# A change to a kernel

A Trainium2 kernel in raw Bass. Each change is traced through the code before it is run; then its result is given, and at the end why.

## The inputs

From the reference program:

~~~python
D_MODEL = 1024
BATCH = 1
SEQ = 256
DEPTH = 1
NSA_HEADS = 8
NSA_KV_GROUPS = 2
NSA_HPG = NSA_HEADS // NSA_KV_GROUPS
NSA_HEAD_DIM = 64
CMP_LEN = 32
CMP_STRIDE = 16
CMP_HIDDEN = 256
SEL_BLOCK = 64
SEL_TOP_N = 16
N_LOCAL_SEL = 2
WINDOW = 512
Q_BLOCK = 128
RET_HEADS = 4
RET_QK_DIM = 128
RET_V_DIM = 256
RET_CHUNK = 128
ROPE_BASE = 10000.0
REL_BUCKETS = 32
REL_MAX_DIST = 128
N_GROUPS = 4
EXPERTS_PER_GROUP = 8
N_EXPERTS = N_GROUPS * EXPERTS_PER_GROUP
EXPERT_TOP_K = 2
EXPERT_FF = 256
EPS = 1e-6
NSA_Q_W = NSA_HEADS * NSA_HEAD_DIM
NSA_KV_W = NSA_KV_GROUPS * NSA_HEAD_DIM
RET_QK_W = RET_HEADS * RET_QK_DIM
RET_V_W = RET_HEADS * RET_V_DIM
SPLITS = (NSA_Q_W, 6 * NSA_KV_W, 3 * NSA_HEADS, RET_QK_W, RET_QK_W, RET_V_W, RET_V_W, D_MODEL, D_MODEL)
IN_PROJ_W = NSA_Q_W + 6 * NSA_KV_W + 3 * NSA_HEADS + 2 * RET_QK_W + 2 * RET_V_W + 2 * D_MODEL
kernel_name = 'hybrid_nsa_retention_hmoe_block'
_drawn_inputs = setup_inputs
def setup_inputs(seed: int = 0) -> dict:
    key = jax.random.key(seed)
    ks = jax.random.split(key, 24)
    f32 = jnp.float32
    def nrm(k, shape, scale):
        return jax.random.normal(k, shape, f32) * scale
    D = D_MODEL
    return {
        'x': nrm(ks[0], (BATCH, SEQ, D), 1.0),
        'rel_bias': nrm(ks[1], (REL_BUCKETS, NSA_HEADS), 0.5),
        'norm_mix': 1.0 + nrm(ks[2], (DEPTH, D), 0.01),
        'w_in': nrm(ks[3], (DEPTH, D, IN_PROJ_W), D ** -0.5),
        'cmp_pos_k': nrm(ks[4], (DEPTH, CMP_LEN, NSA_HEAD_DIM), 0.1),
        'cmp_k_w1': nrm(ks[5], (DEPTH, CMP_LEN * NSA_HEAD_DIM, CMP_HIDDEN), (CMP_LEN * NSA_HEAD_DIM) ** -0.5),
        'cmp_k_w2': nrm(ks[6], (DEPTH, CMP_HIDDEN, NSA_HEAD_DIM), CMP_HIDDEN ** -0.5),
        'cmp_pos_v': nrm(ks[7], (DEPTH, CMP_LEN, NSA_HEAD_DIM), 0.1),
        'cmp_v_w1': nrm(ks[8], (DEPTH, CMP_LEN * NSA_HEAD_DIM, CMP_HIDDEN), (CMP_LEN * NSA_HEAD_DIM) ** -0.5),
        'cmp_v_w2': nrm(ks[9], (DEPTH, CMP_HIDDEN, NSA_HEAD_DIM), CMP_HIDDEN ** -0.5),
        'ret_norm': 1.0 + nrm(ks[10], (DEPTH, RET_V_W), 0.01),
        'w_nsa_up': nrm(ks[11], (DEPTH, NSA_Q_W, D), NSA_Q_W ** -0.5),
        'w_ret_up': nrm(ks[12], (DEPTH, RET_V_W, D), RET_V_W ** -0.5),
        'w_out': nrm(ks[13], (DEPTH, D, D), D ** -0.5),
        'norm_ffn': 1.0 + nrm(ks[14], (DEPTH, D), 0.01),
        'w_router_group': nrm(ks[15], (DEPTH, D, N_GROUPS), D ** -0.5),
        'b_router_group': nrm(ks[16], (DEPTH, N_GROUPS), 0.01),
        'w_router_expert': nrm(ks[17], (DEPTH, D, N_EXPERTS), D ** -0.5),
        'b_router_expert': nrm(ks[18], (DEPTH, N_EXPERTS), 0.01),
        'moe_w_gate': nrm(ks[19], (DEPTH, N_EXPERTS, D, EXPERT_FF), D ** -0.5),
        'moe_w_up': nrm(ks[20], (DEPTH, N_EXPERTS, D, EXPERT_FF), D ** -0.5),
        'moe_w_down': nrm(ks[21], (DEPTH, N_EXPERTS, EXPERT_FF, D), EXPERT_FF ** -0.5),
        'norm_final': 1.0 + nrm(ks[22], (D,), 0.01),
    }
def setup_inputs(seed=0):
    import zlib
    import numpy as np
    out = dict(_drawn_inputs(seed))
    spreads = {}
    factors = {'norm_mix': 3.205,
     'cmp_pos_k': 23.311,
     'ret_norm': 37.26,
     'b_router_group': 40.152,
     'b_router_expert': 32.336,
     'norm_final': 180.055,
     'cmp_pos_v': 63.527,
     'norm_ffn': 8.0}
    for name, (base, spread) in spreads.items():
        noise = np.random.default_rng([zlib.crc32(name.encode()), seed]).standard_normal(out[name].shape)
        drawn = base * np.exp(spread * noise) if base else spread * noise
        out[name] = jnp.asarray(drawn.astype(out[name].dtype))
    for name, factor in factors.items():
        out[name] = (out[name] * factor).astype(out[name].dtype)
    return out
~~~

## The kernel

This version passes the check below. Parts that the changes do not touch are left out, as marked.

~~~python
from contextlib import ExitStack
import numpy as np
import concourse.bass as bass
from concourse import mybir
F32 = mybir.dt.float32
U32 = mybir.dt.uint32
ALU = mybir.AluOpType
ACT = mybir.ActivationFunctionType
AX = mybir.AxisListType.X
P = 128
D, S = 1024, 256
KT = D // P
TT = S // P
HEADS, GROUPS, HD = 8, 2, 64
# ... lines 15 to 20 left out
NG, EPG, NE, FF = 4, 8, 32, 256
# ... lines 22 to 24 left out
NB = NE // BE
ROUNDS = S // C
NVEC = 3 * KT + CMP_LEN
# ... lines 28 to 30 left out
SLOT = KT * 512
# ... lines 32 to 41 left out
def shape_tables():
# ... lines 43 to 48 left out
    ident = np.eye(P, dtype=np.float32)
# ... lines 50 to 63 left out
    io = np.broadcast_to(np.arange(NE, dtype=np.float32), (P, NE))
    tri = (np.arange(P)[:, None] < np.arange(P)[None, :]).astype(np.float32) + np.float32(MEMBER) * np.eye(P, dtype=np.float32)
    fold = np.tile(np.eye(C, dtype=np.float32), (P // C, 1))
    packed = np.concatenate([ident, mc, hm, io, rot, dec, tri, fold, io + np.float32(MEMBER)], 1)
    return dict(buckets=buckets, packed=np.ascontiguousarray(packed))
C_ID = 0
# ... lines 70 to 72 left out
C_ROT = C_IO + NE
# ... lines 74 to 78 left out
BLOCKS = ["qr", "kv0", "kv1", "q", "kr", "w1k", "w1v", "vr0", "vr1", "gr0", "gr1",
          "ga0", "ga1", "gb0", "gb1", "upn", "upr0", "upr1", "out0"]
JOBS = (["qr0", "R", "qr1", "btab"]
        + ["kvcT", "ksT", "vs", "kwT", "vwg", "qT0", "qT1"]
        + ["S0.0", "S0.1", "S1.0", "S1.1", "kr0", "kr1", "S0.2", "S0.3", "S1.2", "S1.3", "hpk", "vrX", "hpv", "hidk"]
        + ["PT0.0", "PT0.1", "vrV", "hidv", "PT1.0", "PT1.1", "vrZ", "vrW", "PT2.0", "PT2.1", "PT3.0", "PT3.1", "cmpkv", ("ScT", 0), "Sc"]
        + ["S0.4", "S0.5", "S1.4", "S1.5", "grX", "grV", "S0.6", "S0.7", "S1.6", "S1.7", "grZ", "PcT", "PV0", "PV1", None]
        + ["PT4.0", "PT4.1", "PT5.0", "PT5.1", "grW", None, None, None, "PV2"]
        + ["PT6.0", "PT6.1", "PT7.0", "PT7.1", "gaX", "gaV", "PV3", "ST0", "ST1", "ST2", "ST3", "gaZ", "gaW", "Y00", "Y01"]
# ... lines 88 to 100 stand in the diff
SEG_BANK0 = dict(first=len(BATCH_C) % 4, body=0, last=0)
SEG_N = {s: [sum((i + SEG_BANK0[s]) % 4 == b for i in range(len(js))) for b in range(4)] for s, js in SEG.items()}
ROUND_N = [SEG_N["first"][b] + (NB - 1) * SEG_N["body"][b] + SEG_N["last"][b] for b in range(4)]
NBANK = 8
PLACE = {}
# ... lines 106 to 120 left out
BLOCK_COLS = {b: 280 * KT if b == "kv1" else 512 * KT for b in BLOCKS + ["out1"]}
DENSE = {b: (sum(list(BLOCK_COLS.values())[:i]), n) for i, (b, n) in enumerate(BLOCK_COLS.items())}
LAST_USE = dict(kv0="vs", kv1="vwg", q="qT1", qr="qr1", kr="kr1", w1k="hpk", w1v="hpv", vr0="vrW", vr1="vrW",
                gr0="grW", gr1="grW", ga0="gaW", ga1="gaW", gb0="gbW", gb1="gbW")
def build(nc, a, out):
    with ExitStack() as ctx:
        def sb(name, shape, dt=F32):
            return ctx.enter_context(nc.sbuf_tensor(name, shape, dt))
        def sem(name):
            return ctx.enter_context(nc.semaphore(name))
        bank = [ctx.enter_context(nc.psum_tensor(f"bank{i}", [P, 512], F32)) for i in range(NBANK)]
# ... lines 132 to 135 left out
        def is_full(job):
            b, n = PLACE[job]
            return full[b], n + 1
        def is_emptied(job):
            b, n = PLACE[job]
            return emptied[b], n + 1
# ... lines 142 to 149 left out
        hT = pair_a[:, 0:2048].rearrange("p (k t) -> p k t", k=KT)
# ... lines 151 to 156 left out
        def early_small(rows, *shape):
            n = int(np.prod(shape))
            v = early[0:rows, early_at[0]:early_at[0] + n]
# ... lines 160 to 166 left out
        Tb_all = sb("Tb", [P, KT + HEADS * S])
        Tb = Tb_all[:, KT:KT + HEADS * S]
        norm_cols = Tb_all[:, 0:KT]
# ... lines 170 to 200 left out
        st = sb("st", [P, 256])
        mneg = early_small(P, TT, HEADS, 2)
        mx = early_small(P, TT, HEADS, 2)
        sums = early_small(P, TT, HEADS, 2)
        coef = early_small(P, TT, HEADS, 2)
        wr = sb("wr", [P, KT, NG + NE])
        rbias = sb("rbias", [P, NG + NE])
        comb = sb("comb", [P, TT, NE])
        comb1 = sb("member", [P, TT, NE])
        ones = sb("ones", [P, P])
        posm = sb("posm", [P, TT, NE])
        selection = sb("selection", [P, 768])
        nround = sb("nround", [P, 16])
        nround_i = sb("nround_i", [P, 1], mybir.dt.int32)
        rt = sb("rt", [P, TT, 128])
        ri = sb("ri", [P, TT, 16], U32)
        nffn = cst[:, C_ROT:C_ROT + D]
        rtmp = yaT[:, 0:2, :].rearrange("p a t -> p (a t)")
        bdram = nc.dram_tensor("bias_rows", (HEADS, P, 384), F32, kind="Internal").ap()
        ident = cst[:, C_ID:C_ID + P]
        maskc = cst[:, C_MC:C_MC + TT * NC16].rearrange("p (t c) -> p t c", t=TT)
        headmask = cst[:, C_HM:C_HM + HEADS]
        tri = cst[:, C_TRI:C_TRI + P]
        fold = cst[:, C_FOLD:C_FOLD + C]
        iota = cst[:, C_IO:C_IO + NE]
# ... lines 226 to 230 left out
        yrT = Tb[:, :].rearrange("p (k t) -> p k t", k=KT)
# ... lines 232 to 239 left out
        m0 = nsa[:, 0:3072]
        hg = m0[:, 0:1024].rearrange("p (k s) -> p k s", k=KT)
        hid_e = wr[:, :, :].rearrange("p k n -> p (k n)")[:, 0:FF]
        selG = selection[:, 0:256].rearrange("p (t e s) -> p t e s", t=TT, e=BE)
# ... lines 244 to 249 stand in the diff
        h2T = nsa[:, 0:1024].rearrange("p (k t) -> p k t", k=KT)
        xe = Tb[:, :].rearrange("p (t d) -> p t d", t=TT)
        final = pair_a[:, 0:2048].rearrange("p (t d) -> p t d", t=TT)
        squared = pair_a[:, 2048:4096].rearrange("p (t d) -> p t d", t=TT)
        xw = Tb[:, :].rearrange("p (k t) -> p k t", k=KT)
# ... lines 255 to 257 left out
        s_cst, s_cst2, s_relone, s_vec, s_tab, s_small, s_rw, s_nf = (sem(n) for n in
# ... lines 259 to 278 left out
        s_mrg = sem("merged_ready")
        s_rm, s_ra, s_re = sem("router_maxima"), sem("router_args"), sem("router_exps")
        s_gu = [sem(f"gate_up_loaded{i}") for i in range(7)]
        s_dw_once = sem("first_down_half_loaded")
        s_dw = [[sem(f"down_half{h}_loaded{i}") for i in range(n)] for h, n in enumerate((11, 10))]
        s_used, s_first_step = sem("gate_up_pieces_used"), sem("last_piece_first_step_loaded")
        s_out1 = sem("out1_loaded")
        s_sq, s_xn, s_xr, s_w = sem("squares_summed"), sem("x_normed"), sem("expert_input_done"), sem("selection_weights_ready")
        s_wr = sem("router_weights_scaled")
        s_nffn, s_nr = sem("ffn_norm_loaded"), sem("rounds_ready")
        s_sel, s_tanh = sem("selection_ready"), sem("expert_tanh")
        s_shift = sem("slots_shifted")
        s_hch = sem("expert_vector_chain")
        s_P1, s_P6, s_P7 = sem("first_product"), sem("sixth_product"), sem("seventh_product")
        s_P1_kept, s_P6_read, s_P7_read = sem("first_product_kept"), sem("sixth_product_read"), sem("seventh_product_read")
        s_T1, s_T2, s_T3, s_T4 = (sem(f"weight_sum{i}") for i in range(1, 5))
        s_swished = sem("gate_quarter_swished")
# ... lines 296 to 301 left out
        def slot(block):
            if block == "out1":
# ... lines 304 to 306 left out
        def loaded(block):
            if block == "out1":
# ... lines 309 to 313 left out
        def cols(block, n):
            return slot(block)[:, 0:KT * n].rearrange("p (k n) -> p k n", k=KT)
# ... lines 316 to 334 left out
        def piece_ready(piece):
            return is_emptied(piece)
# ... lines 337 to 349 left out
        def loads_before(homes, home, r, once=0):
            return len(range(home + once, NE, homes)) + (r - 1) * NB
# ... lines 352 to 387 left out
        def _(sp):
            def load(bi):
                b = BLOCKS[bi]
                if bi >= NSLOT:
                    sp.wait_ge(*is_full(LAST_USE[BLOCKS[bi - NSLOT]]))
                sp.dma_start(slot(b)[:, 0:DENSE[b][1]], dense(b)).then_inc(loaded(b)[0], 16)
            for i, ks in enumerate(FIRST):
# ... lines 395 to 397 left out
                w = slice(KT + ks[0] * S if i else 0, KT + (ks[-1] + 1) * S)
                sp.dma_start(Tb_all[:, w], a["xT"][:, w]).then_inc(s_xT[i], 16)
            sp.dma_start(cst[:, 0:C_MC], a["packed"][:, 0:C_MC]).then_inc(s_cst, 16)
# ... lines 401 to 405 left out
            def expert(v, j, e):
                return v[j:NE - BE + j + 1][bass.ds(e, 1)].rearrange("e p n -> (e p) n")
# ... lines 408 to 413 left out
            def gu_half(e, k):
                w = slice(k * 2 * D, (k + 1) * 2 * D)
# ... lines 416 to 426 left out
            sp.wait_ge(*is_full("PV3"))
            first_dw(2)
            first_dw(8)
            sp.wait_ge(*is_full("Y11"))
            first_dw(3)
            sp.wait_ge(s_y, TT)
            sp.dma_start(slot("out1"), dense("out1")).then_inc(s_out1, 16)
            load(BLOCKS.index("upr1"))
            load(BLOCKS.index("out0"))
# ... lines 436 to 439 left out
            sp.wait_ge(*is_full("yrT3"))
            first_gu(0)
            vec(nffn, a["norm_ffn"][0], s_nffn)
            sp.wait_ge(*is_full("unW"))
# ... lines 444 to 450 left out
            sp.wait_ge(*is_full("urW"))
# ... lines 452 to 454 left out
            sp.wait_ge(*is_full("mT10"))
            sp.wait_ge(*is_full("mT11"))
            first_dw(10, (0,))
            sp.wait_ge(*is_full("out1"))
            first_dw(9, (0,))
            sp.wait_ge(*is_full("out2"))
# ... lines 461 to 463 left out
            sp.wait_ge(*is_full("out3"))
            gu_half(5, 0)
            sp.wait_ge(*is_full("out4"))
# ... lines 467 to 481 left out
            def reload_dw(b):
                for h in range(2):
                    sp.wait_ge(*step_full("body", f"O{h}.c", 0, b - 2))
                    last = (b - 2) * BE + NDW[h]
                    first, end = min(last, (NB - 1) * BE if b == NB - 1 else NE), min(last + BE, (NB - 1) * BE if b < NB - 1 else NE)
                    for e in range(max(first, NDW[h] + DOWN_ONCE[h]), end):
                        round_dw(h, e)
            def first_round():
# ... lines 490 to 494 left out
                for b in range(3, NB):
                    for j in range(BE - 1 if b == NB - 1 else BE):
                        reload_gu(b * BE + j)
                    if b == NB - 1:
                        e = NE - 1
                        sp.wait_ge(*piece_used(0, (e - NGU) // BE, (e - NGU) % BE))
                        home, source = GU[e % NGU].rearrange("p k j n -> p (k j n)"), expert(gate_up_v, BE - 1, NE - BE)
# ... lines 502 to 530 left out
        def _(pool):
            pool.memset(st[:, 250:251], -0.5).then_inc(s_ms, 1)
            pool.memset(ones[:, :], 1.0).then_inc(s_ones, 1)
            pool.wait_ge(s_ms, 1)
            def rstd(n, col):
                pool.wait_ge(s_rs, n)
                pool.tensor_tensor(st[:, col + 32:col + 34], st[:, col:col + 2],
                                   st[:, 250:251].broadcast_to((P, 2)), ALU.pow).then_inc(s_rstd, 1)
            pool.memset(relb[:, :], 1.0).then_inc(s_relone, 1)
            pool.memset(X[:, :, :, :], 0.0)
            pool.memset(Xb[:, :, :, :, :], 0.0)
            pool.memset(Kc[:, :, :, :], 0.0)
            pool.memset(rt[:, :, :], -3e38)
            pool.memset(Pc[:, :, :, :], NEG).then_inc(s_ms, 1)
            pool.wait_ge(s_tab, 32)
            pool.tensor_copy(relb_rep, relb.unsqueeze(2).broadcast_to((BUCKETS + 1, HEADS, P // HEADS))).then_inc(s_rep, 1)
            rstd(1, 0)
            pool.wait_ge(*is_emptied("kvcT"))
            pool.wait_ge(s_vec, 16)
            for i in range(2):
                for g in range(GROUPS):
                    win = X[:, i, g, :].rearrange("p (c u two) -> p u c two", u=8, two=2)
                    for hi in range(2):
                        ins = pool.tensor_tensor(Xb[:, i, 8 * hi:8 * hi + 8, g, 0:NCMP], win[:, :, hi:hi + NCMP, 0],
                                                 vecT[:, 24 + 16 * i + 8 * hi:32 + 16 * i + 8 * hi].unsqueeze(2).broadcast_to((P, 8, NCMP)), ALU.add)
# ... lines 556 to 561 left out
            pool.wait_ge(*is_emptied("hidk"))
            pool.wait_ge(*is_emptied("hidv"))
            link(pool.tensor_tensor(hid2[:, :], hid[:, :], hid[:, :], ALU.mult))
            link(pool.tensor_scalar(hid2[:, :], hid2[:, :], 0.044715, 1.0, ALU.mult, ALU.add))
            pool.tensor_tensor(hid2[:, :], hid2[:, :], hid[:, :], ALU.mult).then_inc(s_garg, 1)
            pool.wait_ge(s_th, 1)
            link(pool.tensor_scalar(hid2[:, :], hid2[:, :], 1.0, 1.0, ALU.mult, ALU.add))
# ... lines 569 to 581 left out
            def router_rstd(t):
                pool.wait_ge(s_rs, 6 + t)
                pool.tensor_tensor(st[:, 36 + t:37 + t], st[:, 4 + t:5 + t], st[:, 250:251], ALU.pow).then_inc(s_rstd, 1)
            pool.wait_ge(s_nffn, 16)
            weighted("out0")
            weighted("out1")
            router_rstd(0)
            weighted("out2")
            weighted("out3")
            weighted("out4")
            router_rstd(1)
            for t in range(TT):
                pool.wait_ge(s_rs, 8 + t)
                pool.tensor_tensor(st[:, 38 + t:39 + t], st[:, 6 + t:7 + t], st[:, 250:251], ALU.pow).then_inc(s_rstd, 1)
        @block.tensor
        def _(pe):
            def begin(job):
                b, n = PLACE[job]
                if n > 0:
                    pe.wait_ge(emptied[b], n)
                return bank[b]
            def done(job, ins):
                ins.then_inc(full[PLACE[job][0]], 1)
            def have(*jobs):
                for j in jobs:
                    pe.wait_ge(*is_emptied(j))
            def mm(o, l, r, s, e):
                return nc.tensor.matmul(o, l, r, start=s, stop=e)
            def features(job, block, c0s, n=512):
                o = begin(job)
                pe.wait_ge(*loaded(block))
                for i, c0 in enumerate(c0s):
                    for k in range(KT):
                        ins = mm(o[:, i * S:(i + 1) * S], cols(block, n)[:, k, c0:c0 + P], hT[:, k, :], k == 0, k == KT - 1)
                done(job, ins)
            def tokens(job, block, ts, c0, w, n=512, h=hT):
                o = begin(job)
                pe.wait_ge(*loaded(block))
                for i, t in enumerate(ts):
                    for k in range(KT):
                        ins = mm(o[:, i * w:(i + 1) * w], h[:, k, t * P:(t + 1) * P], cols(block, n)[:, k, c0:c0 + w],
                                 k == 0, k == KT - 1)
# ... lines 624 to 629 left out
            def transposes(job, srcs):
                o = begin(job)
                for i, s in enumerate(srcs):
                    ins = nc.tensor.transpose(o[:, i * P:(i + 1) * P], s, ident)
                done(job, ins)
            def scores(t, pr):
# ... lines 636 to 638 left out
                for b in range(2):
                    for i in range(2):
                        rows = slice(i * HD, (i + 1) * HD)
                        ins = mm(os[i][:, b * S:b * S + w], qT[rows, pr, t * P:(t + 1) * P],
                                 Kd[rows, pr // 2, b * S:b * S + w], True, True)
# ... lines 644 to 651 left out
            def attend(pr):
                j = f"PV{pr}"
                have(*[f"PT{2 * pr + i}.{b}" for i in range(2) for b in range(2)])
# ... lines 655 to 667 left out
            def attend_blocks():
                have("PcT")
                for pr in range(PAIRS):
                    j, rows = f"PV{pr}", slice(pr * 2 * NC16, (pr + 1) * 2 * NC16)
                    o = begin(j) if pr >= 2 else ps(j)
                    ins = accumulate(o[:, 0:S], Vc[rows, 2 * pr:2 * pr + 2, :].rearrange("p h d -> p (h d)"), PcT[rows, :], pr >= 2, pr < 2)
# ... lines 674 to 677 left out
            for i in range(WARM):
                mm(o1[:, 0:P], ones[:, :], ones[:, :], True, True)
            def raw_queries(k):
                pe.wait_ge(s_xw, k + 1)
                for i, o in enumerate((o0, o1)):
                    for j in range(2):
                        h = 2 * i + j
                        ins = nc.tensor.matmul(o[:, j * S:(j + 1) * S], cols("qr", 512)[:, k, h * P:(h + 1) * P], xw[:, k, :],
                                               start=k == 0 and j == 0, stop=k == KT - 1, skip_group_check=True)
                    if k == KT - 1:
                        done(f"qr{i}", ins)
            for i, ks in enumerate(FIRST):
                pe.wait_ge(s_first[i], 16)
                for k in ks:
                    if k < KT - 1:
# ... lines 693 to 695 left out
            for t in range(TT):
                pe.wait_ge(s_diag, t + 1)
                ins = mm(o[:, t * P:(t + 1) * P], ones[:, :], diag[:, t * P:(t + 1) * P], True, True)
            done("R", ins)
            raw_queries(KT - 1)
# ... lines 701 to 831 left out
            for h in range(RH):
                o = begin(f"ST{h}")
                mm(o[:, 0:S], qkT[:, 1, h, 0:P], qkT[:, 0, h, :], True, True)
                done(f"ST{h}", mm(o[:, S:384], qkT[:, 1, h, P:S], qkT[:, 0, h, P:S], True, True))
# ... lines 836 to 843 left out
            def retain(t, hp):
                j = f"Y{t}{hp}"
                o = begin(j)
                for i in range(2):
                    h = 2 * hp + i
                    oo = o[:, i * RV:(i + 1) * RV]
                    ins = mm(oo, STs[:, h, t * P:(t + 1) * P], vr[:, 0, h * RV:(h + 1) * RV], True, t == 0)
                    if t == 1:
                        ins = mm(oo, STs[:, h, S:384], vr[:, 1, h * RV:(h + 1) * RV], False, True)
                done(j, ins)
            have(*[f"ST{h}" for h in range(RH)])
            have("vrX", "vrW")
# ... lines 856 to 885 left out
            have(*[f"PV{i}" for i in range(4)])
# ... lines 887 to 911 left out
            have(*[f"yrT{i}" for i in range(4)])
# ... lines 913 to 927 left out
            uW = begin("urW")
# ... lines 929 to 942 left out
            def output(o, t, kh, c0, c1):
                if c0 < 512:
                    w = cols("out0", 512)[:, 4 * kh:4 * kh + 4, c0:c1]
                    return product(o[:, 0:c1 - c0], mergedT[t][kh], w, kh == 0, kh == 1)
                w = slot("out1").rearrange("p (a k n) -> p k a n", a=2, k=KT)[:, 4 * kh:4 * kh + 4]
# ... lines 948 to 950 left out
            o0 = begin("out0")
            have("mT00")
            pe.wait_ge(*loaded("out0"))
# ... lines 954 to 956 left out
            done("urW", product(uW[:, :], r22, u21, False, True))
            merged_transposes(1, 1, 3)
            have("mT01")
            done("out0", output(o0, 0, 1, 0, 512))
            o1 = begin("out1")
            pe.wait_ge(*loaded("out1"))
# ... lines 963 to 968 left out
                transposes(j, [x[:, t, k * P:(k + 1) * P] for k in range(k0, k1)])
            def route(t, ks):
                o = begin(f"route{t}") if ks[0] == 0 else ps(f"route{t}")
                for k in ks:
# ... lines 973 to 978 stand in the diff
                    pe.wait_ge(s_member, 1)
                    mm(o[:, 0:NE], ones[:, :], comb1[:, 0, :], True, False)
                pe.wait_ge(s_M, t + 1)
                for i in range(2):
                    ins = mm(o[:, 0:NE], tri, onehot[:, t, i, :], i == 0 and t == 0, i == 1)
                done(f"pos{t}", ins)
            def counts():
                o = begin("counts")
                pe.wait_ge(s_member, 2)
                for t in range(TT):
                    ins = mm(o[:, 0:NE], ones[:, :], comb1[:, t, :], t == 0, t == 1)
                done("counts", ins)
            stream_transposes("x2T00")
            done("out1", output(o1, 0, 1, 512, D))
            o2 = begin("out2")
            have("mT10")
            output(o2, 1, 0, 0, 512)
            stream_transposes("x2T01")
            have("mT11")
# ... lines 998 to 1006 stand in the diff
            output(o4, 1, 0, 768, D)
            places(0)
            stream_transposes("x2T11")
            done("out4", output(o4, 1, 1, 768, D))
            have("x2T10")
            route(1, range(4))
            stream_transposes("x2T12")
            have("x2T11")
            route(1, range(4, 6))
            have("x2T12")
            route(1, range(6, KT))
            def add(q, l, r, s, e, w=512):
                return nc.tensor.matmul(bank[4 + q][:, 0:w], l, r, start=s, stop=e, skip_group_check=True)
            def steps(seg, r, b, weights):
# ... lines 1021 to 1069 left out
                def weight_transposes(n):
                    pe.wait_ge(s_w, n + 1)
                    o = start(f"WT.c")
                    for t in range(TT):
                        ins = nc.tensor.transpose(o[:, t * P:(t + 1) * P], selW[:, t, :, :].rearrange("p e s -> p (e s)"), ident)
                    end(f"WT.c", ins)
                def gate_up():
                    o = start("GU.c")
                    for i in range(PIECES_GU):
# ... lines 1079 to 1092 left out
                        for k in range(2):
                            if halved:
                                pe.wait_ge(*(wait if k else (s_first_step, 16)))
                            for j in range(BE):
                                ins = mm(o[j * C:(j + 1) * C, :], hg[:, 2 * i + k, j * C:(j + 1) * C], w[:, k, j, :],
# ... lines 1098 to 1103 left out
                def turn_hidden():
                    out("GU.c")
                    o = start("HT.c")
                    for f in range(2):
                        ins = nc.tensor.transpose(o[:, f * P:(f + 1) * P], hid_e[:, f * P:(f + 1) * P], ident)
                    end("HT.c", ins)
                def down(h):
# ... lines 1111 to 1113 left out
                    for f in range(2):
                        for j in range(BE):
                            ins = mm(o[j * C:(j + 1) * C, :], hide[:, f, j * C:(j + 1) * C],
                                     weights[j][1][h][:, f, :], f == 0, f == 1)
                    end(f"O{h}.c", ins)
                def combine(h):
                    out(f"O{h}.c")
                    for t in range(TT):
                        ins = add(2 * t + h, selWT[:, t * P:(t + 1) * P], o_sb[:, h, :], False, False)
# ... lines 1123 to 1126 left out
                if seg == "last":
                    pe.wait_ge(s_nf, 16)
                    for h in range(2):
                        o = start(f"NF{h}.c")
                        end(f"NF{h}.c", mm(o[:, :], ones[0:1, :], nf[0:1, h * 512:(h + 1) * 512], True, True))
# ... lines 1132 to 1146 left out
                def final_sums(q, ts=range(TT)):
                    w = slice(q % 2 * 256, q % 2 * 256 + 256)
# ... lines 1149 to 1154 left out
                def down_piece(q, f, o):
# ... lines 1156 to 1158 left out
                    for j in range(BE):
                        ins = mm(o[j * C:(j + 1) * C, 0:256], hide[:, f, j * C:(j + 1) * C], w[:, j, :], f == 0, f == 1)
# ... lines 1161 to 1206 left out
        def _(act):
            def take(job):
                act.wait_ge(*is_full(job))
                return ps(job)
            def freed(job, ins):
                ins.then_inc(emptied[PLACE[job][0]], 1)
            def copy(job, dst, src, scale=1.0):
                freed(job, nc.scalar.activation(dst, src, ACT.Copy, scale=scale))
# ... lines 1215 to 1223 left out
            copy("btab", etab[:, :], o[:, 0:384])
            act.wait_ge(*is_emptied("btab"))
# ... lines 1226 to 1229 left out
            copy("vs", vsel[:, :, :], o[:, 0:2 * P].rearrange("p (t d) -> p t d", t=TT))
            act.wait_ge(*is_emptied("R"))
# ... lines 1232 to 1236 left out
            copy("vwg", vwin[:, :, :], o[:, 0:304].rearrange("p (t d) -> p t d", t=TT))
            act.wait_ge(*is_emptied("vwg"))
            nc.scalar.activation(sg[:, :, :], vwin[:, :, P:P + 24], ACT.Tanh, scale=0.5).then_inc(s_sg, 1)
            act.wait_ge(s_ms, 2)
            for i, nm in enumerate(("cmp_k_w2", "cmp_v_w2")):
                act.dma_start(w2[:, i, :, :], a[nm][0].rearrange("(k p) d -> p k d", p=P)).then_inc(s_small, 16)
            for i in range(2):
                o = take(f"qT{i}")
                copy(f"qT{i}", qT[:, 2 * i:2 * i + 2, :], o[:, :].rearrange("p (a t) -> p a t", a=2), HD ** -0.5)
            act.dma_start(wr[:, :, NE:NE + NG], a["w_router_group"][0].rearrange("(k p) g -> p k g", p=P)).then_inc(s_rw, 16)
            act.dma_start(wr[:, :, 0:NE], a["w_router_expert"][0].rearrange("(k p) g -> p k g", p=P)).then_inc(s_rw, 16)
            act.dma_start(rbias[:, NE:NE + NG], a["b_router_group"].broadcast_to((P, NG))).then_inc(s_rw, 16)
            act.dma_start(rbias[:, 0:NE], a["b_router_expert"].broadcast_to((P, NE))).then_inc(s_rw, 16)
# ... lines 1250 to 1257 left out
            def probs_out(h):
                for b in range(2):
# ... lines 1260 to 1262 left out
                    copy(f"PT{h}.{b}", PT[:, h % 4, b, :], o[:, 0:384])
            def swish(t, n):
# ... lines 1265 to 1267 left out
                else:
                    act.wait_ge(*{(0, 1): (s_P6_read, NTH["gr"]), (1, 1): (s_P7_read, NTH["gr"]), (1, 0): is_emptied("grW")}[t, n])
                    src = y[:, t, n * 512:(n + 1) * 512]
                nc.scalar.activation(dst, src, ACT.Tanh, scale=0.5).then_inc(s_gt, 1)
            def keep_first(group):
                act.wait_ge(s_P1, NTH[group])
                nc.scalar.activation(results(group)[2], ps(f"{group}X")[:, :], ACT.Copy).then_inc(s_P1_kept, 1)
            exps(0)
            exps(1)
            def hidden_part(i):
                o = take("hp" + "kv"[i])
                copy("hp" + "kv"[i], hpart[:, i, :], o[:, 0:CMP_HID])
# ... lines 1280 to 1283 left out
            copy("hidk", hid[:, 0:64], o[:, 0:64])
# ... lines 1285 to 1287 left out
            copy("vrX", vr[:, 0, 0:512], o[:, :])
            probs_out(0)
            o = take("hidv")
            copy("hidv", hid[:, 64:128], o[:, 0:64])
# ... lines 1292 to 1298 left out
            for g in range(GROUPS):
                for r in range(2):
                    nc.scalar.activation(Kc[r * HD:(r + 1) * HD, g, r, :], o[r * HD:(r + 1) * HD, g * 16:(g + 1) * 16],
                                         ACT.Copy, scale=0.5).then_inc(s_ac, 1)
            o = take("ScT")
            copy("ScT", ScT[:, :], o[:, 0:S])
# ... lines 1305 to 1312 left out
            copy("PcT", PcT[:, :], o[:, 0:S])
# ... lines 1314 to 1318 left out
            for pr in range(2):
                o = take(f"PV{pr}")
                copy(f"PV{pr}", yaT[:, pr, :], o[:, 0:S])
            swish(1, 1)
            o = take("PV2")
            copy("PV2", yaT[:, 2, :], o[:, 0:S])
# ... lines 1325 to 1327 left out
            def gate_tanh(group, q):
                dst = {"ga": gate_a, "gb": gate_b}[group][:, q // 2, q % 2 * 512:q % 2 * 512 + 512]
                s = {"ga": s_ga, "gb": s_gb}[group]
                if q == 0:
                    ins = nc.scalar.activation(dst, take(f"{group}X")[:, :], ACT.Tanh, scale=0.5)
                    freed(f"{group}X", ins)
                    act.wait_ge(*is_emptied(f"{group}X"))
                    nc.scalar.activation(st[:, 224:225], ident[:, 0:1], ACT.Copy).then_inc(s, 1)
                    return
                act.wait_ge(*{1: (s_P6_read, NTH[group]), 3: (s_P7_read, NTH[group]), 2: is_emptied(f"{group}W")}[q])
                nc.scalar.activation(dst, results(group)[q], ACT.Tanh, scale=0.5).then_inc(s, 1)
            def merged_out(t, n):
                j = f"mT{t}{n}"
                o = take(j)
                copy(j, mergedT[t][n], o[:, :].rearrange("p (k t) -> p k t", k=4))
            act.wait_ge(*is_full("PT7.1"))
            keep_first("ga")
            o = take("PV3")
            copy("PV3", yaT[:, 3, :], o[:, 0:S])
# ... lines 1347 to 1362 left out
            def squares(i, piece):
# ... lines 1364 to 1367 left out
                nc.scalar.activation(x_squared[:, 0:c1 - c0], x[:, t, c0:c1], ACT.Square, scale=D ** -0.5,
                                     accum_out=st[:, 204 + i:205 + i]).then_inc(s_sq, 1)
            def turned(j):
                piece, k0, k1 = TURNED[j]
# ... lines 1372 to 1385 stand in the diff
                nc.scalar.activation(bank[4 + q][:, :], x[:, q // 2, (q % 2) * 512:(q % 2 + 1) * 512], ACT.Copy).then_inc(s_seed, 1)
            def exps_router(t):
                act.wait_ge(s_rm, 2 * t + 1)
                nc.scalar.activation(rt[:, t, 108:109], rt[:, t, 48:49], ACT.Copy, scale=-1.0).then_inc(s_ra, 1)
                act.wait_ge(s_ra, 2 * t + 1)
# ... lines 1391 to 1393 left out
                nc.scalar.activation(rt[:, t, 115:116], rt[:, t, 96:97], ACT.Copy, scale=-1.0).then_inc(s_ra, 1)
                act.wait_ge(s_ra, 2 * t + 2)
                nc.scalar.activation(rt[:, t, 106:107], rt[:, t, 97:98], ACT.Exp, bias=rt[:, t, 115:116]).then_inc(s_re, 1)
            squares(0, "out0")
            turned("x2T00")
            squares(1, "out1")
# ... lines 1400 to 1405 stand in the diff
            turned("x2T10")
            squares(3, "out3")
            turned("x2T11")
            exps_router(0)
            squares(4, "out4")
# ... lines 1411 to 1414 left out
            def steps(seg, r, b):
                def out_of(job, dst, src=slice(0, 512)):
                    k, _ = place(seg, job, r, b)
                    act.wait_ge(*step_full(seg, job, r, b))
                    nc.scalar.activation(dst, bank[k][:, src], ACT.Copy).then_inc(emptied[k], 1)
# ... lines 1420 to 1424 left out
                if seg == "first":
                    out_of("F0.n", hg[:, 0:2, :].rearrange("p k s -> p (k s)"), slice(0, 2 * P))
# ... lines 1427 to 1436 left out
                out_of("HT.c", hide.rearrange("p f s -> p (f s)"), slice(0, 2 * P))
                out_of("WT.c", selWT[:, :], slice(0, S))
                if seg == "body":
                    out_of("O0.c", o_sb[:, 0, :])
            def one_round(r):
# ... lines 1442 to 1452 left out
                nc.scalar.activation(st[:, 223:224], ident[:, 0:1], ACT.Copy)
            rounds(act, one_round, "scalar")
            for i, (t, h) in enumerate(SUMMED):
                act.wait_ge(s_sum, i + 1)
                nc.scalar.activation(squared[:, t, h * 512:(h + 1) * 512], bank[4 + 2 * t + h][:, :], ACT.Square, scale=D ** -0.5,
                                     accum_out=st[:, 210 + 2 * t + h:211 + 2 * t + h]).then_inc(s_fsq, 1)
            for t in range(TT):
                act.wait_ge(s_xnf, t + 1)
                act.wait_ge(s_rstd, 8 + t)
                nc.scalar.activation(final[:, t, 0:512], final[:, t, 0:512], ACT.Copy, scale=st[:, 38 + t:39 + t]).then_inc(s_fq, 1)
# ... lines 1463 to 1465 left out
        def _(dve):
# ... lines 1467 to 1472 left out
            def take(job):
                dve.wait_ge(*is_full(job))
                return ps(job)
# ... lines 1476 to 1485 left out
            for t in range(TT):
                dve.wait_ge(s_x[t], 16)
                ins = V.tensor_tensor_reduce(gr[:, t, :], x[:, t, :], x[:, t, :], 1.0, 0.0, ALU.mult, ALU.add,
                                             st[:, 200 + t:201 + t])
            link(ins)
            tsc(st[:, 0:2], st[:, 200:202], 1.0 / D, EPS, ALU.mult, ALU.add).then_inc(s_rs, 1)
            weighted_x(len(FIRST) - 1)
            dve.wait_ge(s_rstd, 1)
            dve.wait_ge(s_cst, 16)
            for t in range(TT):
                tsc(diag[:, t * P:(t + 1) * P], ident, st[:, 32 + t:33 + t], None, ALU.mult, ALU.bypass).then_inc(s_diag, 1)
            o = take("R")
            dve.wait_ge(s_xw, KT)
# ... lines 1499 to 1502 left out
            def rotate(nm, s, i, turns):
# ... lines 1504 to 1509 left out
                lo, hi = slice(0, 64), slice(64, P)
                V.tensor_tensor(tmp[lo], ov[hi], turns[hi, 1:2, :].broadcast_to((64, 2, S)), ALU.mult)
                freed(j, V.tensor_tensor(tmp[hi], ov[lo], turns[lo, 1:2, :].broadcast_to((64, 2, S)), ALU.mult))
                dve.wait_ge(*is_emptied(j))
                V.tensor_tensor(q, q, tmp, ALU.add).then_inc(s_rot, 1)
# ... lines 1515 to 1517 left out
            dve.wait_ge(*is_emptied("R"))
# ... lines 1519 to 1533 left out
            def left_sums(v, s, sums):
                a11, a12, a21, a22 = left(v)
                V.tensor_tensor(s[0], a21, a22, ALU.add).then_inc(sums, 1)
# ... lines 1537 to 1557 left out
            def second_weight_sum(group):
                b11, _, _, b22 = quarters(group)
                dve.wait_ge(*is_full(f"{group}V"))
                dve.wait_ge(s_T3, NTH[group])
                V.tensor_tensor(b22, b22, b11, ALU.subtract).then_inc(s_T2, 1)
            def fourth_weight_sum(group):
                _, _, b21, b22 = quarters(group)
                dve.wait_ge(*is_full(f"{group}X"))
                dve.wait_ge(s_T2, NTH[group])
                V.tensor_tensor(b21, b21, b22, ALU.subtract).then_inc(s_T4, 1)
            def fifth_product(group):
# ... lines 1569 to 1573 left out
                dve.wait_ge(*is_emptied(f"{group}Z"))
                freed(f"{group}V", V.tensor_tensor(c12, o[:, :], c22, ALU.add))
            def sixth_product(group):
                c12 = results(group)[1]
                dve.wait_ge(s_P6, NTH[group])
                dve.wait_ge(*is_emptied(f"{group}V"))
                V.tensor_tensor(c12, ps(f"{group}W")[:, :], c12, ALU.add).then_inc(s_P6_read, 1)
            def seventh_product(group):
                c22 = results(group)[3]
                dve.wait_ge(s_P7, NTH[group])
                V.tensor_tensor(c22, ps(f"{group}W")[:, :], c22, ALU.add).then_inc(s_P7_read, 1)
# ... lines 1585 to 1594 left out
            def biased(h):
                dve.wait_ge(s_U[h], 16)
                if h >= 4:
                    dve.wait_ge(*is_full(f"PT{h - 4}.1"))
# ... lines 1599 to 1607 left out
                for t in range(TT):
                    dve.wait_ge(*is_emptied(f"S{t}.{h}"))
# ... lines 1610 to 1658 left out
            dve.wait_ge(*is_emptied("Sc"))
# ... lines 1660 to 1674 left out
            def swish(t, n):
# ... lines 1676 to 1681 left out
                else:
                    V.scalar_tensor_tensor(g, g, 1.0, y[:, t, n * 512:(n + 1) * 512], ALU.add, ALU.mult).then_inc(s_swished, 1)
# ... lines 1684 to 1700 left out
            V.tensor_tensor(wr[:, :, :], wr[:, :, :], vecT[:, KT:2 * KT].unsqueeze(2).broadcast_to((P, KT, NG + NE)), ALU.mult).then_inc(s_wr, 1)
# ... lines 1702 to 1705 left out
            def retained(t, hp):
# ... lines 1707 to 1714 left out
                tsc(st[:, 8 + 4 * i:10 + 4 * i], st[:, 120:124].rearrange("p (a b) -> p b a", b=2)[:, 1, :], EPS, None,
                    ALU.add, ALU.bypass).then_inc(s_rs, 1)
# ... lines 1717 to 1721 left out
            def gated(t):
                for q in range(2):
                    dve.wait_ge(*is_emptied(f"Y{t}{q}"))
                if t == 0:
                    dve.wait_ge(*is_emptied("grX"))
# ... lines 1727 to 1740 left out
            for i in range(4):
                dve.wait_ge(*is_emptied(f"PV{i}"))
# ... lines 1743 to 1768 left out
            for i in range(4):
                dve.wait_ge(*is_emptied(f"yrT{i}"))
# ... lines 1771 to 1778 left out
            def merge(t, n):
                w = slice(n * 512, n * 512 + 512)
                V.tensor_tensor(gate_a[:, t, w], gate_a[:, t, w], gate_b[:, t, w], ALU.add).then_inc(s_mrg, 1)
# ... lines 1782 to 1794 left out
            dve.wait_ge(*is_emptied("unX"))
            freed("urX", gate_up("ur", 0, take("urX")[:, :]))
            dve.wait_ge(*is_emptied("urX"))
# ... lines 1798 to 1806 left out
            dve.wait_ge(*is_emptied("unW"))
# ... lines 1808 to 1813 left out
            dve.wait_ge(*is_emptied("urW"))
# ... lines 1815 to 1832 left out
            def places(t):
# ... lines 1834 to 1837 left out
                dve.wait_ge(*is_emptied(f"pos{t}"))
# ... lines 1839 to 1843 left out
            def router(t):
# ... lines 1845 to 1849 left out
                dve.wait_ge(*is_emptied(f"route{t}"))
# ... lines 1851 to 1858 left out
                V.tensor_tensor(onehot[:, t, :, :], iota.unsqueeze(1).broadcast_to((P, 2, NE)),
                                ri[:, t, 8:10].unsqueeze(2).broadcast_to((P, 2, NE)), ALU.is_equal).then_inc(s_M, 1)
                dve.wait_ge(s_M, t + 1)
                V.tensor_tensor(comb1[:, t, :], onehot[:, t, 0, :], onehot[:, t, 1, :], ALU.add).then_inc(s_member, 1)
# ... lines 1863 to 1876 left out
            def count_rounds():
                o = take("counts")
                freed("counts", V.tensor_reduce(nround[:, 0:1], o[:, 0:NE], AX, ALU.max))
                dve.wait_ge(*is_emptied("counts"))
# ... lines 1881 to 1897 left out
            def steps(seg, r, b):
# ... lines 1899 to 1905 left out
                def hidden():
                    dve.wait_ge(s_tanh, n + 1)
                    k, _ = place(seg, "GU.c", r, b if seg == "body" else 0)
                    V.scalar_tensor_tensor(hid_e, th_sb, 1.0, bank[k][:, 0:FF], ALU.add, ALU.mult).then_inc(s_hch, 1)
# ... lines 1910 to 1919 left out
                if seg == "first":
                    if not isinstance(r, int):
                        V.tensor_scalar(posm[:, :, :], posm[:, :, :], -float(C), None, ALU.add, ALU.bypass).then_inc(s_shift, 1)
# ... lines 1923 to 1964 left out
            def mean_square(t):
                V.scalar_tensor_tensor(st[:, 6 + t:7 + t], st[:, 210 + 2 * t:211 + 2 * t], EPS, st[:, 211 + 2 * t:212 + 2 * t],
                                       ALU.add, ALU.add).then_inc(s_rs, 1)
# ... lines 1968 to 1987 left out
def columns(x, norm_mix, norm_ffn, ret_norm, pos_k, pos_v):
    xT = x[0].reshape(S, KT, P).transpose(2, 1, 0).reshape(P, KT * S)
    xT = np.concatenate([np.asarray(norm_mix)[0].reshape(KT, P).T, xT], 1)
    rows = [np.asarray(v)[0].reshape(-1, P) for v in (norm_mix, norm_ffn, ret_norm, pos_k, pos_v)]
# ... lines 1992 to 2028 left out
~~~

## The check

Each version is built for the chip and then run in the instruction-level simulator with its race detector on. The run must end, and the outputs must be finite and agree with the reference within bounds. A version can fail by a data race, a semaphore race, a deadlock, NaN or inf, wrong values, a read of memory that it has not written, or a refusal by the build. The simulator fills memory that was never written with NaN and refuses most reads of bytes that still belong to an earlier tile.

## Change 1, to the kernel above

~~~diff
--- before.py
+++ after.py
@@ -88,13 +88,14 @@
         + ["gbX", "gbV", "Y10", "Y11", "gbZ", "gbW", "unX", "unV", "yrT0", "yrT1", "yrT2", "yrT3", "unZ", "unW"])
 BANK0 = 5
 END_JOBS = [("urX", 3), ("urV", 4), ("urZ", 5), ("urW", 7), ("mT00", 2), ("mT01", 1), ("out0", 6), ("mT11", 0), ("out1", 5),
-            ("mT10", 2), ("x2T00", 1), ("out2", 4), ("x2T01", 3), ("route0", 0), ("out3", 1), ("x2T10", 2), ("out4", 3),
+            ("mT10", 2), ("x2T00", 1), ("out2", 4), ("x2T01", 3), ("route0T", 7), ("route0", 0), ("out3", 1), ("x2T10", 2), ("out4", 3),
             ("pos0", 1), ("x2T11", 0), ("route1", 0), ("x2T12", 2), ("pos1", 2), ("counts", 2)]
 PIECES = dict(out0=(0, 0, 512), out1=(0, 512, 1024), out2=(1, 0, 512), out3=(1, 512, 768), out4=(1, 768, 1024))
 TURNED = dict(x2T00=("out0", 0, 4), x2T01=("out1", 4, 8), x2T10=("out2", 0, 4), x2T11=("out3", 4, 6), x2T12=("out4", 6, 8))
 NTH = dict(vr=1, gr=2, ga=3, gb=4, un=5, ur=6)
 BATCH_C = ["GU.c", "HT.c", "WT.c"]
 PIECES_GU = KT // 2
+ROUTE_ROWS = (slice(0, NG + NE), slice(64, 64 + NG + NE))
 FINAL_C = ["NF0.c", "NF1.c"]
 SUMMED = ((0, 0), (1, 0), (0, 1), (1, 1))
 SEG = dict(first=["G0.n", "F0.n", "G1.n"], body=BATCH_C + ["G0.n", "O0.c", "G1.n", "O1.c"], last=FINAL_C + BATCH_C + [f"O{q}.c" for q in range(4)])
@@ -244,6 +245,7 @@
         onehot = selection[:, 256:384].rearrange("p (t a e) -> p t a e", t=TT, a=2)
         selW = selection[:, 256:512].rearrange("p (t e s) -> p t e s", t=TT, e=BE)
         selWT = selection[:, 512:768]
+        routeT = selection[:, 512:512 + P]
         o_sb = nsa[:, 3072:4096].rearrange("p (h n) -> p h n", h=2)
         m1 = cst[:, C_ROT + D:C_ROT + D + 512]
         hide, th_sb = m1[:, 0:256].rearrange("p (f s) -> p f s", f=2), m1[:, 256:512]
@@ -973,6 +975,17 @@
                     ins = mm(o[:, 0:NG + NE], h2T[:, k, :], wr[:, k, :], k == 0, k == KT - 1)
                 if ks[-1] == KT - 1:
                     done(f"route{t}", ins)
+            def route_turned():
+                o = begin("route0T")
+                for k in range(KT):
+                    ins = mm(o[ROUTE_ROWS[k % 2], 0:P], wr[:, k, :], h2T[:, k, :], k < 2, k >= KT - 2)
+                done("route0T", ins)
+            def route_back():
+                have("route0T")
+                o = begin("route0")
+                for i, rows in enumerate(ROUTE_ROWS):
+                    ins = mm(o[:, 0:NG + NE], routeT[rows, :], ident[rows, rows], i == 0, i == 1)
+                done("route0", ins)
             def places(t):
                 o = begin(f"pos{t}")
                 if t == 1:
@@ -998,9 +1011,10 @@
             done("out2", output(o2, 1, 1, 0, 512))
             pe.wait_ge(s_wr, 1)
             have("x2T00", "x2T01")
-            route(0, range(KT))
+            route_turned()
             o3 = begin("out3")
             output(o3, 1, 0, 512, 768)
+            route_back()
             stream_transposes("x2T10")
             done("out3", output(o3, 1, 1, 512, 768))
             o4 = begin("out4")
@@ -1372,14 +1386,14 @@
                 t = PIECES[piece][0]
                 o = take(j)
                 if t == 1:
-                    act.wait_ge(*is_full("route0"))
+                    act.wait_ge(*is_full("route0T"))
                 copy(j, h2T[:, k0:k1, :], o[:, 0:(k1 - k0) * P].rearrange("p (k t) -> p k t", k=k1 - k0))
             def normed(t):
                 act.wait_ge(s_rstd, 6 + t)
                 act.wait_ge(s_xr, (2, 5)[t])
                 nc.scalar.activation(xe[:, t, :], xe[:, t, :], ACT.Copy, scale=st[:, 36 + t:37 + t]).then_inc(s_xn, 1)
             def seed(q):
-                act.wait_ge(*is_emptied(("out2", "out1", "out0", "urW")[q]))
+                act.wait_ge(*is_emptied(("out2", "out1", "out0", "route0T")[q]))
                 for piece, (t, c0, c1) in PIECES.items():
                     if (t, c0 // 512) == divmod(q, 2):
                         act.wait_ge(*piece_ready(piece))
@@ -1400,6 +1414,9 @@
             turned("x2T01")
             seed(1)
             normed(0)
+            o = take("route0T")
+            nc.scalar.activation(routeT[ROUTE_ROWS[0], :], o[ROUTE_ROWS[0], 0:P], ACT.Copy)
+            copy("route0T", routeT[ROUTE_ROWS[1], :], o[ROUTE_ROWS[1], 0:P])
             squares(2, "out2")
             seed(0)
             seed(2)
~~~

### Trace

1. The hunks in order.
- `END_JOBS`: the job `("route0T", 7)` is inserted after `x2T01`. It touches bank 7, `full[7]` and `emptied[7]`, and is the use after `urW`.
- `ROUTE_ROWS`: rows 0:36 and 64:100, since `NG + NE` = 36.
- `routeT`: `selection[:, 512:640]`, the first half of the columns of `selWT`.
- `route_turned`, `route_back`: new matmuls into bank 7 and bank 0 that read `wr`, `h2T`, `routeT`, `ident`.
- TensorE order: `route(0, ...)` becomes `route_turned()`, and `route_back()` follows the first half of `out3`.
- `turned`: the wait for t = 1 moves from `full` of `route0` to `full` of `route0T`.
- `seed`: q = 3 waits on `route0T` emptied instead of `urW`.
- ScalarE: two copies from bank 7 into `routeT`; only the second increments `emptied[7]`.

2. Counts on bank 7. Let `urW` be use n of bank 7; `route0T` is then use n+1. The lines that fill `PLACE` are left out. `begin("route0T")` waits `emptied[7] >= n+1`, the value of `is_emptied("urW")`. `done("route0T")` brings `full[7]` to n+2, which `take` waits for, and `copy` brings `emptied[7]` to n+2. Does a later job count on bank 7 shift? No later entry of `END_JOBS` names bank 7, the `SEG` jobs use banks modulo 4, and `add` writes `bank[4 + q]` behind the seeds. The counts agree.

3. `route_turned` by hand. k = 0: out `o[0:36, 0:128]`, lhsT `wr[:, 0, :]` is [128, 36], rhs `h2T[:, 0, :]` is [128, 128], start set. k = 1: out `o[64:100, 0:128]`, start set. k = 2 to 5 alternate with neither flag. k = 6 and 7 carry stop. Two groups are open in one bank: does the second start clear the bits of the first? The Trainium skill, "PSUM — Partial Sum Buffer", states that a first matmul clears bits over the bank only on the quadrants it writes. k = 0 covers partitions 0 to 63, k = 1 covers 64 to 127. These are disjoint, so each group accumulates its four terms. All eight contract over 128 rows, so they share one row tile.

4. Inputs of `route_turned`. `pe.wait_ge(s_wr, 1)` and `have("x2T00", "x2T01")` stand directly before the call and cover `wr` and all eight k slices of `h2T`. Can `h2T` be overwritten early for t = 1? `turned("x2T10")` waits `is_full("route0T")`, incremented on the k = 7 matmul, now the last t = 0 reader. That wait moved together with the reader.

5. The ScalarE copies. `take("route0T")` orders both after the matmuls. The first reads `o[0:36, 0:128]`, the second `o[64:100, 0:128]`, exactly the written regions, so no unwritten PSUM is read. Their neighbours `normed(0)` and `squares(2, "out2")` touch `xe`, `x`, `x_squared` and `st`, none of which overlaps `routeT`. The first copy carries no increment. Does the increment on the second cover it for `have("route0T")`? The same PSUM page calls the ScalarE queue strict FIFO, and fires an attached update on completion of its own instruction. It does not state that an earlier instruction has completed by then. The two writes go to disjoint partitions, and the order for the first rests on the in-order queue alone; this is a small doubt.

6. `seed(3)` writes all of `bank[7]`. It now waits `is_emptied("route0T")`, value n+2, which includes `urW` at n+1. The call to `seed(3)` is left out. The printed lines from `turned("x2T01")` to `seed(2)` hold seeds 1, 0 and 2, and `seed(3)` does not appear before the copies. The overwrite is therefore behind the reads of bank 7.

7. Aliasing of `routeT`. `selWT` is written by `out_of("WT.c", ...)` on ScalarE inside the rounds. Those depend on routing, which depends on `route0` being full, so `route_back` has finished reading by then. `onehot` and `selW` end at column 512 and do not overlap. No earlier writer of columns 512:640 is printed.

8. Deadlock. `route_back` stalls TensorE until ScalarE reaches the copies. Before them ScalarE needs `turned("x2T01")`, `seed(1)` and `normed(0)`. `x2T01`, `out0` and `out1` are issued before `route_turned`. `normed(0)` needs `s_rstd >= 6`, from `router_rstd(0)`, and `s_xr >= 2`, and GpSimd runs `weighted("out0")`, `weighted("out1")`, `router_rstd(0)` in that order, all tied to t = 0. The VectorE order around `router(0)` is left out. If `s_rs >= 6` were produced after `take("route0")` a cycle would form, but nothing printed shows it. `begin("route0")` waits on `mT11` emptied as before. No cycle appears in the printed lines.

9. `route_back` values. i = 0: lhsT `routeT[0:36, :]` is [36, 128], rhs `ident[0:36, 0:36]`, out `o[:, 0:36]`, start set. i = 1: lhsT `routeT[64:100, :]`, rhs `ident[64:100, 64:100]`, a 36×36 identity, same output, accumulating, stop set. The sum of even-k and odd-k partials transposed back is the former logit tile [128 tokens, 36]. Both operands of each matmul start on the same partition, 0 or 64, which is a legal tile position. The arithmetic is right if the two writes are ordered.

10. Ordering of those two writes. The contraction is 36 rows, so i = 0 occupies the row tile at partition 0 and i = 1 the row tile at partition 64. Both write bank 0, partitions 0 to 127, columns 0:36. The loop issues them back to back: `have("route0T")` and `begin("route0")` come before the first, and `done("route0", ins)` hangs on the second only. Is program order enough? The Trainium skill, "PSUM — Partial Sum Buffer", states that different row tiles cannot access one bank at the same time, that software must synchronise them, and that such writes of four or more fp32 columns raised the collision error. "TensorE: Matmul & The Clock Gate" states that matmuls on distinct row groups run concurrently, starting a few nanoseconds apart. Here 36 columns are written on every quadrant with no semaphore between the two instructions. The passing code keeps row tiles apart in `scores`, where `rows` for i writes `os[i]`, and in `attend_blocks`, where each `pr` has its own job. The suspicion stays open and holds on every schedule.

11. Weighing. The counts, flags, shapes and waits of steps 2 to 9 close, with a small doubt on the first copy, which would also be a race, and an unseen VectorE order in step 8. The fault of step 10 is certain in structure: two TensorE writes from different row tiles into bank 0 with nothing between them. The version is expected to build and then fail at the second matmul of `route_back` with a PSUM bank conflict; a refusal at build time for the same pair is the lesser possibility.

Verdict before the run: it fails with a data race (chance of passing: 17 in 100).

### Result

The version failed with a data race.

~~~text
PsumBankConflict: PSUM bank conflict (core 0): PE WRITE(bank0) and the earlier PE WRITE(bank0) both use PSUM bank 0, partitions 0-31, and nothing orders them: the earlier instruction is PE instruction #590 and engine PE is only synchronized with PE instructions through #585. PSUM collision: two Tensor Engine matmuls from different row tiles (stationary operands at SBUF partitions 0 and 64, tiling mode 64x128) write the same PSUM bank quadrant (partitions 0-127 and 0-127) without ordering. The PE array runs different row tiles of one tiling mode concurrently; on trn2 this is NRT error 1004 (PSUM_COLLISION) at 4 or more fp32 columns per matmul and silently wrong sums at 1-2 columns.
Prior Instruction I-1323 :  PE Matmult wait:S[emptied0]>=13 out=[dt.float32@bank0_set:[[512, 128], [1, 36]]] in=[dt.float32@cst_set:[[1928, 36], [1, 36]], dt.float32@selection_set+512:[[768, 36], [1, 128]]] start_tensor_calc=True stop_tensor_calc=False tile_size=(64, 128) tile_position=(0, 0) 
Current Instruction I-1324 :  PE Matmult out=[dt.float32@bank0_set:[[512, 128], [1, 36]]] in=[dt.float32@cst_set+123456:[[1928, 36], [1, 36]], dt.float32@selection_set+49664:[[768, 36], [1, 128]]] start_tensor_calc=False stop_tensor_calc=True tile_size=(64, 128) tile_position=(64, 0)  update:S[full0]++1
~~~

## Trying a fix

Step 10 found this fault: I-1323 (PE #590) reads `routeT` at partition 0, I-1324 at partition 64, and both write bank 0. PE is synchronized only through #585. The repair can make the second matmul wait for the first one's completion; `s_wr`, already at 1, can carry that increment.

~~~diff
--- before.py
+++ after.py
@@ -985,5 +985,9 @@
                 o = begin("route0")
                 for i, rows in enumerate(ROUTE_ROWS):
+                    if i == 1:
+                        pe.wait_ge(s_wr, 2)
                     ins = mm(o[:, 0:NG + NE], routeT[rows, :], ident[rows, rows], i == 0, i == 1)
+                    if i == 0:
+                        ins.then_inc(s_wr, 1)
                 done("route0", ins)
             def places(t):
~~~

The first matmul completes before `s_wr` reaches 2, so the second row tile cannot overlap it; bank counts stay as they are. The new increment follows the TensorE wait for `s_wr` at 1, so earlier waits are safe, unless a left-out line counts that semaphore further. The run had already passed both ScalarE copies and the first matmul, which eases steps 5 and 8. Later aliasing of `routeT` and router rounding are the remaining risks. Chance of passing: 87 in 100.

The patched version gave wrong values.

~~~text
output 0 (1, 256, 1024): relative error 3.618e-01 (under 2e-2 is asked for); farthest at (0, 184, 726): 38.098052978515625 for 684.9553833007812
~~~

### A second try, on top of the first

The collision is gone; a second fault that it hid now shows. Element (0, 184, 726) lies in token tile t = 1, columns 512 to 1023. That is q = 3, which `seed(3)` copies from `x` into `bank[7]`; column 726 is bank column 214. `add` has `start=False` there in the printed call, and a ScalarE write sets no written-bits. The seed survives only where an earlier matmul left them set. `urW` filled all 512 columns. With `("route0T", 7)`, the starts at k = 0 and 1 clear the whole bank, and only columns 0:128 are set again. In columns 128:512 the first sum overwrites the residual. `route0T` needs a bank without a seed. Bank 0 is idle once `mT11` is copied and restarts at `route0`; `seed(3)` must wait for `urW` again. The other seeded banks keep their jobs.

~~~diff
--- before.py
+++ after.py
@@ -89,5 +89,5 @@
 BANK0 = 5
 END_JOBS = [("urX", 3), ("urV", 4), ("urZ", 5), ("urW", 7), ("mT00", 2), ("mT01", 1), ("out0", 6), ("mT11", 0), ("out1", 5),
-            ("mT10", 2), ("x2T00", 1), ("out2", 4), ("x2T01", 3), ("route0T", 7), ("route0", 0), ("out3", 1), ("x2T10", 2), ("out4", 3),
+            ("mT10", 2), ("x2T00", 1), ("out2", 4), ("x2T01", 3), ("route0T", 0), ("route0", 0), ("out3", 1), ("x2T10", 2), ("out4", 3),
             ("pos0", 1), ("x2T11", 0), ("route1", 0), ("x2T12", 2), ("pos1", 2), ("counts", 2)]
 PIECES = dict(out0=(0, 0, 512), out1=(0, 512, 1024), out2=(1, 0, 512), out3=(1, 512, 768), out4=(1, 768, 1024))
@@ -1398,5 +1398,5 @@
                 nc.scalar.activation(xe[:, t, :], xe[:, t, :], ACT.Copy, scale=st[:, 36 + t:37 + t]).then_inc(s_xn, 1)
             def seed(q):
-                act.wait_ge(*is_emptied(("out2", "out1", "out0", "route0T")[q]))
+                act.wait_ge(*is_emptied(("out2", "out1", "out0", "urW")[q]))
                 for piece, (t, c0, c1) in PIECES.items():
                     if (t, c0 // 512) == divmod(q, 2):
~~~

Bank 7 keeps the written-bits of `urW`, so the sums add to the seed again. TensorE already has `mT11` before `route_turned`, and `route_back` already waits for the copies, so bank 0 adds no cycle. Its later jobs each count one use more; the left-out lines that fill `PLACE` and the round counts likely derive that from `END_JOBS`. A fixed count there, or a changed near-tie in routing, is the remaining risk. Chance of passing: 88 in 100.

The patched version passed the check.

The run confirms both patches together: the semaphore on `s_wr` and `route0T` in bank 0. It was not run on a chip. They cure both faults and give up the overlap of the two row tiles and the place in bank 7. "`route0T` needs a bank without a seed" is too strong: a matmul before the seed that set the bits of columns 128:512 of bank 7 again, on all four quadrants, would also serve. The second try guessed at the lines that fill `PLACE` and the round counts.

## Why change 1 failed

Two rules decide the case, both from the Trainium skill, "PSUM — Partial Sum Buffer". The first: matmuls of different row tiles cannot access one bank at the same time, and software must synchronise them where they share a bank and quadrant. Before the change, `route(0, range(KT))` contracted over all 128 rows each time, in a single row tile.

The second: a first matmul clears the written-bits over the whole bank on the quadrants it writes, a matmul sets them only on its own columns, and ScalarE writes leave them alone. A matmul without the start flag overwrites where the bit is clear. Before the change, `urW` was the last matmul job in bank 7 ahead of `seed(3)` and covered every column, so the seed was added to.

A chip would be harmed too (not run): 36 columns is above the four at which that page reports error 1004. The lost seed would raise no error on a chip, only wrong numbers.

The trace in hindsight. Step 10 decided the first fault. The second was not looked for: step 2 notes that `add` writes `bank[4 + q]` behind the seeds, step 3 states how starts clear a bank's bits, and step 6 checks only the order of `seed(3)`, not the bits that it relies on.

Step 7 misstates one bound: `onehot` is `selection[:, 256:384]` and ends at column 384, and only `selW` ends at 512; its conclusion that neither overlaps `routeT` holds.

The first result settles step 11's lesser possibility: the build accepted the pair. It also settles step 8's doubt, since I-1324 was reached without a deadlock.

Step 5's doubt, the first copy without an increment, drew no report in any run, and the patched version passed with the copies unchanged. That says nothing about a chip.

Steps 2, 6, 7 and 8 rested on left-out lines: the filling of `PLACE`, the call to `seed(3)`, earlier writers of `selection`, and the VectorE order. Step 6's wait on `route0T` was in the first try, which drew no race report but gave wrong values; the patched version waits on `urW` again.

To carry over. When a change splits a contraction into matmuls whose stationary operands start at different SBUF partitions, check whether they write the same PSUM bank and quadrant. If they do, and both run in one tiling mode, program order on TensorE is not enough: the second must wait until the first completes, as through a semaphore, or one of them must write another bank or quadrant, or both must use one row tile. When a change puts a job into a bank that ScalarE or VectorE seeds later, check also which written-bits its start leaves clear: waits and counts do not show them.
